# A change to a kernel

A Trainium2 kernel in Tile. Each change is traced through the code before it is run; then its result is given, and at the end why.

## The inputs

From the reference program:

~~~python
D_MODEL = 2048
BATCH = 1
SEQ = 256
DEPTH = 1
N_MEM = 256
RET_HEADS = 8
RET_QK_DIM = 128
RET_V_DIM = 256
D_RET_QK = RET_HEADS * RET_QK_DIM
D_RET_V = RET_HEADS * RET_V_DIM
RET_CHUNK = 128
RNN_WIDTH = D_MODEL
RNN_BLOCKS = 16
RNN_BLOCK = RNN_WIDTH // RNN_BLOCKS
RNN_CONV = 4
RG_C = 8.0
XA_HEADS = 4
XA_HEAD_DIM = D_MODEL // XA_HEADS
D_FF = 5632
FFN_CONV = 3
ROPE_BASE = 10000.0
NORM_EPS = 1e-6
GN_EPS = 1e-5
MAX_POS_OFFSET = 1024
kernel_name = "hybrid_retention_rglru_gated_merge"
~~~

The reference program's inputs, by name, type and shape:

~~~text
x: float32 [1, 256, 2048]
mem: float32 [1, 256, 2048]
positions: int32 [1, 256]
norm_mix_w: float32 [1, 2048]
w_in: float32 [1, 2048, 14336]
ret_gn_w: float32 [1, 2048]
rnn_conv_w: float32 [1, 4, 2048]
rnn_conv_b: float32 [1, 2048]
rg_w_a: float32 [1, 16, 128, 128]
rg_b_a: float32 [1, 2048]
rg_w_x: float32 [1, 16, 128, 128]
rg_b_x: float32 [1, 2048]
rg_lambda: float32 [1, 2048]
w_proj_ret: float32 [1, 2048, 2048]
w_proj_rnn: float32 [1, 2048, 2048]
w_mix_out: float32 [1, 2048, 2048]
norm_xa_w: float32 [1, 2048]
norm_mem_w: float32 [1, 2048]
xa_w_q: float32 [1, 2048, 2048]
xa_w_k: float32 [1, 2048, 2048]
xa_w_v: float32 [1, 2048, 2048]
xa_w_o: float32 [1, 2048, 2048]
norm_ffn_w: float32 [1, 2048]
ffn_w_up: float32 [1, 2048, 11264]
ffn_conv_w: float32 [1, 3, 11264]
ffn_conv_b: float32 [1, 11264]
ffn_w_down: float32 [1, 5632, 2048]
final_norm_w: float32 [2048]
~~~

## The kernel

This version passes the check below.

~~~python
from contextlib import ExitStack
import numpy as np
import concourse.bass as bass
import concourse.tile as tile
from concourse import mybir
from concourse._compat import with_exitstack
F32 = mybir.dt.float32
F32R = mybir.dt.float32r
I32 = mybir.dt.int32
AF = mybir.ActivationFunctionType
ALU = mybir.AluOpType
AX = mybir.AxisListType
P = 128
D = 2048
S = 256
NT = D // P
HEADS = 8
DK = 128
DV = 256
XH = 4
XD = D // XH
FF = 5632
NF = FF // P
BW = 512
KC = 4
KH = 2
RAW_BUFS = 3
PART_BUFS = 6
AHEAD = 2
WARM = 8
URGENT = 5
EPS = 1e-6
GN_EPS = 1e-5
FF_PARTS = [4, 4, 3]
O_Q, O_K, O_V, O_G = 0, 1024, 2048, 4096
O_XR, O_YR, O_GA, O_GB = 6144, 8192, 10240, 12288
C_ID, C_INVF, C_SIGN, C_DEC = 0, 128, 129, 130
C_WIDTH = 130 + HEADS * S
def constants():
    c = np.zeros((P, C_WIDTH), np.float32)
    c[:, C_ID : C_ID + P] = np.eye(P, dtype=np.float32)
    half = DK // 2
    inv = np.float32(10000.0) ** (
        -np.arange(half, dtype=np.float32) * np.float32(2.0) / np.float32(DK)
    )
    c[:, C_INVF] = np.concatenate([inv, inv])
    c[:, C_SIGN] = np.where(np.arange(P) < half, 1.0, -1.0)
    rel = np.arange(S, dtype=np.float64)[None, :] - np.arange(P, dtype=np.float64)[:, None]
    for h in range(HEADS):
        lg = np.log1p(-(2.0 ** (-5.0 - h)))
        dec = np.where(rel >= 0, np.exp(lg * np.maximum(rel, 0.0)), 0.0) * DK**-0.5
        c[:, C_DEC + h * S : C_DEC + (h + 1) * S] = dec
    return c
@with_exitstack
def hybrid_layer(
    ctx: ExitStack,
    tc: tile.TileContext,
    x: bass.AP,
    mem: bass.AP,
    positions: bass.AP,
    w_in: bass.AP,
    rg_w_a: bass.AP,
    rg_w_x: bass.AP,
    w_proj_ret: bass.AP,
    w_proj_rnn: bass.AP,
    w_mix_out: bass.AP,
    xa_w_q: bass.AP,
    xa_w_k: bass.AP,
    xa_w_v: bass.AP,
    xa_w_o: bass.AP,
    ffn_w_up: bass.AP,
    ffn_w_down: bass.AP,
    final_norm_w: bass.AP,
    consts: bass.AP,
    x_t: bass.AP,
    mem_t: bass.AP,
    by_feature: bass.AP,
    out: bass.AP,
):
    nc = tc.nc
    act, dve, pe, pool, sp = nc.scalar, nc.vector, nc.tensor, nc.gpsimd, nc.sync
    cp = ctx.enter_context(tc.tile_pool(name="cp", bufs=1))
    wp = ctx.enter_context(tc.tile_pool(name="wp", bufs=2))
    bp = ctx.enter_context(tc.tile_pool(name="bp", bufs=27))
    tp = ctx.enter_context(tc.tile_pool(name="tp", bufs=10))
    sp_ = ctx.enter_context(tc.tile_pool(name="sp", bufs=2))
    pm = ctx.enter_context(tc.tile_pool(name="pm", bufs=3, space=bass.MemoryType.PSUM))
    px = ctx.enter_context(tc.tile_pool(name="px", bufs=2, space=bass.MemoryType.PSUM))
    count = [0]
    def nm(s):
        count[0] += 1
        return f"{s}_{count[0]}"
    def big(shape, dt=F32, s="b"):
        return bp.tile(shape, dt, tag="big", name=nm(s))
    def tmp(s="t"):
        return tp.tile([P, 2, S], F32, tag="tmp", name=nm(s))
    def acc():
        return pm.tile([P, 2, BW], F32, tag="acc", name=nm("acc"))
    def small(shape=(P, 2, S)):
        return px.tile(list(shape), F32, tag="sm", name=nm("sm"))
    def load_rows(src, c, cs=slice(0, BW), t=None):
        if t is None:
            t = big([P, 2, BW], s="nat")
        rows = src[0].rearrange("(t p) d -> p t d", p=P)
        sp.dma_start(out=t[:, :, cs], in_=rows[:, :, c * BW + cs.start : c * BW + cs.stop])
        return t
    NF2 = 2 * NF
    pa = cp.tile([P, P], F32, name="pa")
    pb = cp.tile([P, 80], F32, name="pb")
    pf = cp.tile([P, 4, NF2], F32, name="pf")
    act.dma_start(out=pa[:, 0:16], in_=by_feature[:, 0:16])
    cid = cp.tile([P, C_DEC], F32, name="cid")
    ident = cid[:, C_ID : C_ID + P]
    invf = cid[:, C_INVF : C_INVF + 1]
    sign = cid[:, C_SIGN : C_SIGN + 1]
    ones = cp.tile([P, P], F32, name="ones")
    dve.memset(ones, 1.0)
    mhalf = cp.tile([P, 8], F32, name="mhalf")
    dve.memset(mhalf, -0.5)
    early = sp_.tile([P, 1], F32, tag="pt3", bufs=2, name="early")
    act.activation(early, ones[:, 0:1], AF.Identity, scale=ones[:, 1:2])
    warm = px.tile([P, 2, S], F32, tag="sm", name="warm")
    for _ in range(WARM):
        pe.matmul(warm[:, 0, 0:P], ones, ones, start=True, stop=True)
    w0 = w_in[0]
    plan = []
    for g in range(2):
        for c in (O_Q, O_K):
            plan += [(w0, 0, NT, c + g * BW), (w0, 0, NT, O_V + g * 1024 + (c == O_K) * BW)]
        plan += [(w0, 0, NT, O_G + g * 1024 + b * BW) for b in range(2)]
    for b in range(4):
        plan += [(w0, 0, NT, c + b * BW) for c in (O_XR, O_YR)]
    for c, w in ((O_GB, w_proj_rnn[0]), (O_GA, w_proj_ret[0])):
        for b in range(4):
            plan += [(w0, 0, NT, c + b * BW), (w, 0, NT, b * BW)]
    plan += [(w_mix_out[0], 0, NT, b * BW) for b in range(4)]
    plan += [(w, 0, NT, b * BW) for b in range(4) for w in (xa_w_k[0], xa_w_q[0])]
    plan += [(w, 0, NT, b * BW) for w in (xa_w_v[0], xa_w_o[0]) for b in range(4)]
    b0 = 0
    for nb_ in FF_PARTS:
        for b in range(b0, b0 + nb_):
            plan += [(ffn_w_up[0], 0, NT, c + b * BW) for c in (0, FF)]
        plan += [(ffn_w_down[0], b0 * BW, 4 * nb_, b * BW) for b in range(4)]
        b0 += nb_
    stream = [(w, row + k * P, c) for w, row, nk, c in plan for k in range(0, nk, KC)]
    ahead, taken, gemms = [], [0], [0]
    xin = []
    def load_x(n):
        while len(xin) < n:
            t = big([P, 2, BW], s="nat")
            rows = x[0].rearrange("(t p) d -> p t d", p=P)
            c = len(xin) * BW
            act.dma_start(out=t, in_=rows[:, :, c : c + BW])
            xin.append(t)
    def prefetch(n):
        while len(ahead) < n and taken[0] < len(stream):
            w, row, c = stream[taken[0]]
            taken[0] += 1
            raw = wp.tile([P, KC, BW], F32, tag="raw", bufs=RAW_BUFS, name=nm("raw"))
            src = w[row : row + KC * P, c : c + BW].rearrange("(k p) n -> p k n", p=P)
            first = taken[0] == 1
            if taken[0] <= 4:
                xs.load(2 * taken[0] - 1)
            for a, b in ((0, 1), (1, 2), (2, 4)) if first else ((0, 2), (2, 4)) if taken[0] <= 3 else ((0, 4),):
                sp.dma_start(out=raw[:, a:b, :], in_=src[:, a:b, :])
                if a == 0 and taken[0] <= 4:
                    xs.load(2 * taken[0])
            if first:
                sp.dma_start(out=pa[:, 16:P], in_=by_feature[:, 16:P])
                sp.dma_start(out=cid, in_=consts[:, 0:C_DEC])
                sp.dma_start(out=pb, in_=by_feature[:, P : P + 80])
                sp.dma_start(out=pf.rearrange("p a n -> p (a n)"), in_=by_feature[:, P + 80 :])
            parts = []
            for k in range(0, KC, KH):
                if taken[0] <= 4:
                    xs[2 * (taken[0] - 1) + k // KH]
                hi = wp.tile([P, KH, BW], F32R, tag="hi", bufs=PART_BUFS, name=nm("hi"))
                lo = wp.tile([P, KH, BW], F32R, tag="lo", bufs=PART_BUFS, name=nm("lo"))
                for cs in (slice(k, k + 1), slice(k + 1, k + 2)) if first and k == 0 else (slice(k, k + KH),):
                    ds = slice(cs.start - k, cs.stop - k)
                    if first and k == 0:
                        dve.tensor_copy(hi[:, ds], raw[:, cs, :])
                    else:
                        act.copy(hi[:, ds], raw[:, cs, :])
                    dve.tensor_tensor(
                        out=lo[:, ds], in0=raw[:, cs, :], in1=hi[:, ds].bitcast(F32), op=ALU.subtract
                    )
                parts.append((hi, lo))
            ahead.append(((row, c), parts))
            if taken[0] >= 4:
                load_x(min(4, 2 * (taken[0] - 3)))
    pending, step = [], [0]
    def later(n, fn):
        pending.append((step[0] + n + 1, fn))
    def chunks(nk, w, row, c):
        w_, row_, nk_, c_ = plan[gemms[0]]
        assert (row_, nk_, c_) == (row, nk, c) and w_.tensor is w.tensor, (gemms[0], row, nk, c)
        gemms[0] += 1
        for k in range(0, nk, KC):
            prefetch(1)
            (r_, c_), parts = ahead.pop(0)
            assert (r_, c_) == (row + k * P, c)
            prefetch(AHEAD)
            yield k, parts
            step[0] += 1
            due = [p for p in pending if p[0] <= step[0]]
            pending[:] = [p for p in pending if p[0] > step[0]]
            for _, fn in due:
                fn()
    def gemm_t(w, row, st, nk, col):
        accs = [acc(), acc()]
        first = gemms[0] == 0
        phase = 0
        for k0, parts in chunks(nk, w, row, col):
            last = k0 + KC >= nk
            tiles = [(kk, j) for j in range(2) for kk in range(KC)]
            if first and k0 == 0:
                runs = [[(t, pr, kk, j) for t in (0, 1)] for pr in range(2) for kk in range(KC) for j in range(2)]
            elif last:
                runs = [[(t, pr, kk, j) for kk, j in tiles] for pr in range(2) for t in (1 - pr, pr)]
            else:
                runs = [[(t, pr, kk, j) for pr in range(2) for kk, j in tiles] for t in (phase, 1 - phase)]
                phase = 1 - phase
            for i, run in enumerate(runs):
                for t, pr, kk, j in run:
                    k = k0 + kk
                    sx = st[k // 2][:, k % 2, :]
                    part = parts[kk // KH][t][:, kk % KH, (2 * pr + j) * P : (2 * pr + j + 1) * P]
                    a = accs[pr][:, j, :]
                    if t == 1:
                        a, sx = a[:, S:BW], sx[:, 0:S]
                    pe.matmul(
                        a, part, sx, start=k == 0 and t == 0, stop=k == nk - 1 and t == 0, skip_group_check=True
                    )
                if i + 1 == len(runs) // 2 and not last:
                    st[(k0 + KC) // 2 + 1]
        return accs
    def products_n(o, sx, hi, lo, tt, start, stop):
        h = sx[:, tt * P : (tt + 1) * P]
        l = sx[:, S + tt * P : S + (tt + 1) * P]
        pe.matmul(o, h, hi, start=start, stop=False)
        pe.matmul(o, l, hi, start=False, stop=False)
        pe.matmul(o, h, lo, start=False, stop=stop)
    def gemm_n(w, row, st, nk, col):
        a = acc()
        for k0, parts in chunks(nk, w, row, col):
            for tt in range(2):
                for kk in range(KC):
                    k = k0 + kk
                    hi, lo = (t[:, kk % KH, :] for t in parts[kk // KH])
                    products_n(a[:, tt, :], st[k // 2][:, k % 2, :], hi, lo, tt, k == 0, k == nk - 1)
        return a
    def product(o, l, r, start, stop):
        for i, (a, b) in enumerate(((l[0], r[0]), (l[0], r[1]), (l[1], r[0]))):
            pe.matmul(o, a, b, start=start and i == 0, stop=stop and i == 2, skip_group_check=True)
    def halves(t, j, cs=slice(0, S)):
        return t[:, j, cs], t[:, j, S + cs.start : S + cs.stop]
    def transposed(rows):
        for k in range(0, rows.shape[2], 2 * P):
            t = small()
            for j in range(2):
                for tt in range(2):
                    pe.transpose(
                        t[:, j, tt * P : (tt + 1) * P], rows[:, tt, k + j * P : k + (j + 1) * P], ident
                    )
            yield t
    def joined(a, s="j"):
        c = tmp("c")
        o = tmp(s)
        with tc.high_priority(URGENT):
            act.copy(c, a[:, :, S:BW])
            dve.tensor_tensor(out=o, in0=a[:, :, 0:S], in1=c, op=ALU.add)
        return o
    def split_pair(src, scale=None):
        t = big([P, 2, BW], F32R, s="s")
        if scale is None:
            act.copy(t[:, :, 0:S], src)
            dve.tensor_tensor(out=t[:, :, S:BW], in0=src, in1=t[:, :, 0:S].bitcast(F32), op=ALU.subtract)
        else:
            act.mul(t[:, :, 0:S], src, scale)
            dve.scalar_tensor_tensor(
                out=t[:, :, S:BW], in0=src, scalar=scale, in1=t[:, :, 0:S].bitcast(F32),
                op0=ALU.mult, op1=ALU.subtract,
            )
        return t
    def split_rows(a, r):
        hi, lo = (big([P, 2, BW], F32R, s="v") for _ in range(2))
        for tt in range(2):
            c = r[:, tt : tt + 1]
            act.mul(hi[:, tt, :], a[:, tt, :], c)
            dve.scalar_tensor_tensor(
                out=lo[:, tt, :], in0=a[:, tt, :], scalar=c, in1=hi[:, tt, :].bitcast(F32),
                op0=ALU.mult, op1=ALU.subtract,
            )
        return hi, lo
    def split_cols(src, wcol):
        t = big([P, 2, BW], F32R, s="s")
        for j in range(2):
            act.activation(t[:, j, 0:S], src[:, j, :], AF.Identity, scale=wcol(j))
            dve.scalar_tensor_tensor(
                out=t[:, j, S:BW], in0=src[:, j, :], scalar=wcol(j), in1=t[:, j, 0:S].bitcast(F32),
                op0=ALU.mult, op1=ALU.subtract,
            )
        return t
    half_rs0 = cp.tile([P, 2], F32, name="half_rs0")
    def col(t, base):
        return lambda i: t[:, base + i : base + i + 1]
    p_mix, p_cb = col(pa, 0), col(pa, 80)
    def p_cw(i, t):
        return pa[:, 16 + i * 16 + t : 17 + i * 16 + t]
    p_xa, p_mem, p_ffn = (col(pb, b) for b in (32, 48, 64))
    def spread_tokens(r):
        diag = tmp("diag")
        bc = small((P, S))
        for tt in range(2):
            dve.tensor_scalar_mul(diag[:, 0, tt * P : (tt + 1) * P], ident, r[:, tt : tt + 1])
            pe.matmul(
                bc[:, tt * P : (tt + 1) * P], ones, diag[:, 0, tt * P : (tt + 1) * P], start=True, stop=True
            )
        act.copy(rsb, bc)
    def rsqrt_small(ap, n, scale, eps):
        v = sp_.tile([P, n], F32, tag="rv", bufs=4, name=nm("rv"))
        dve.tensor_scalar(out=v, in0=ap, scalar1=scale, scalar2=eps, op0=ALU.mult, op1=ALU.add)
        o = sp_.tile([P, n], F32, tag="ro", bufs=5, name=nm("ro"))
        pool.tensor_tensor(out=o, in0=v, in1=mhalf[:, 0:n], op=ALU.pow)
        return o
    class Pairs(list):
        def __init__(self, src, wcol):
            self.src, self.wcol, self.raw = src, wcol, []
        def load(self, n):
            while len(self.raw) < n:
                k2 = len(self.raw)
                t = tmp("xt")
                src = self.src[:, 2 * k2 : 2 * k2 + 2, :]
                if k2 == 0 and self is xs:
                    sp.dma_start(out=t[:, 0, :], in_=src[:, 0, :])
                    act.dma_start(out=t[:, 1, :], in_=src[:, 1, :])
                else:
                    sp.dma_start(out=t, in_=src)
                self.raw.append(t)
        def __getitem__(self, i):
            while len(self) <= i:
                k2 = len(self)
                self.load(min(NT // 2, k2 + 3))
                self.append(split_cols(self.raw[k2], lambda j: self.wcol(2 * k2 + j)))
            return list.__getitem__(self, i)
    xs = Pairs(x_t, p_mix)
    qacc = gemm_t(w0, 0, xs, NT, O_Q)
    posi = big([P, S], I32, s="posi")
    sp.dma_start(out=posi, in_=positions[0].partition_broadcast(P))
    def rms(rows, pin=False):
        ss = sp_.tile([P, 2, 4], F32, tag="ss0", name=nm("ss"))
        for c in range(4):
            for tt in range(2):
                junk = tp.tile([P, BW], F32, tag="tmp", name=nm("junk"))
                i = act.activation(junk, rows[c][:, tt, :], AF.Square, accum_out=ss[:, tt, c : c + 1])
                if pin:
                    tc.keep_in_program_order(i)
        var = sp_.tile([P, 2], F32, tag="var", name=nm("var"))
        dve.tensor_reduce(out=var, in_=ss, axis=AX.X, op=ALU.add)
        return rsqrt_small(var, 2, 1.0 / D, EPS)
    rs0 = rms(xin, pin=True)
    dve.tensor_scalar_mul(half_rs0, rs0, 0.5)
    rsb = cp.tile([P, S], F32, name="rsb")
    rsb2 = rsb[:, None, :].to_broadcast([P, 2, S])
    def scaled(a, s):
        z = joined(a, s)
        dve.tensor_tensor(out=z, in0=z, in1=rsb2, op=ALU.mult)
        return z
    half_gn = pb[:, 16:32]
    dve.tensor_scalar_mul(half_gn, half_gn, 0.5)
    cos = cp.tile([P, S], F32, name="cos")
    sin = cp.tile([P, S], F32, name="sin")
    TWO_PI = 2.0 * np.pi
    C1 = 6.28125
    C2 = float(np.float32(np.round((TWO_PI - C1) * 2.0**17) / 2.0**17))
    C3 = TWO_PI - C1 - C2
    MAGIC = 12582912.0
    def tables():
        spread_tokens(rs0)
        ang, turns, red = (tmp("rot")[:, 0, :] for _ in range(3))
        dve.tensor_copy(ang, posi)
        dve.tensor_scalar_mul(ang, ang, invf)
        dve.tensor_scalar(out=turns, in0=ang, scalar1=1.0 / TWO_PI, scalar2=MAGIC, op0=ALU.mult, op1=ALU.add)
        dve.tensor_scalar_add(turns, turns, -MAGIC)
        dve.scalar_tensor_tensor(out=red, in0=turns, scalar=-C1, in1=ang, op0=ALU.mult, op1=ALU.add)
        dve.scalar_tensor_tensor(out=red, in0=turns, scalar=-C2, in1=red, op0=ALU.mult, op1=ALU.add)
        dve.scalar_tensor_tensor(out=red, in0=turns, scalar=-C3, in1=red, op0=ALU.mult, op1=ALU.add)
        dve.tensor_scalar(out=red, in0=red, scalar1=3.1415925, scalar2=-3.1415925, op0=ALU.min, op1=ALU.max)
        act.activation(sin, red, AF.Sin)
        dve.scalar_tensor_tensor(out=ang, in0=red, scalar=-1.0, in1=red, op0=ALU.mult, op1=ALU.max)
        dve.tensor_scalar(out=ang, in0=ang, scalar1=-1.0, scalar2=float(np.pi / 2), op0=ALU.mult, op1=ALU.add)
        act.activation(cos, ang, AF.Sin)
        dve.scalar_tensor_tensor(out=sin, in0=sin, scalar=sign, in1=rsb, op0=ALU.mult, op1=ALU.mult)
        dve.tensor_tensor(out=cos, in0=cos, in1=rsb, op=ALU.mult)
    later(1, tables)
    def rotated(a):
        o = []
        cb = cos[:, None, :].to_broadcast([P, 2, S])
        for pr in range(2):
            q = joined(a[pr], "q")
            ta, tb = tmp("ta"), tmp("tb")
            dve.tensor_tensor(out=ta, in0=q, in1=cb, op=ALU.mult)
            for lo_, hi_ in ((0, 64), (64, 128)):
                dve.tensor_tensor(
                    out=tb[lo_:hi_], in0=q[64 - lo_ : 128 - lo_],
                    in1=sin[64 - lo_ : 128 - lo_, None, :].to_broadcast([64, 2, S]), op=ALU.mult,
                )
            dve.tensor_add(ta, ta, tb)
            o.append(split_pair(ta))
        return o
    ret = []
    def finish_head(g, hh, raw):
        for t in transposed(raw):
            ret.append(split_cols(t, lambda j: half_gn[:, g * 8 + hh * 2 + j : g * 8 + hh * 2 + j + 1]))
    def retain(g, qr, kr, vs, dec, gates):
        stats = sp_.tile([P, 8, 2], F32, tag="mv", name=nm("mv"))
        raws = []
        def scores(hh):
            sc = small((P, 384))
            k, q = kr[hh // 2], qr[hh // 2]
            product(sc[:, 0:S], halves(k, hh % 2, slice(0, P)), halves(q, hh % 2), True, True)
            late = slice(P, S)
            product(sc[:, S : S + P], halves(k, hh % 2, late), halves(q, hh % 2, late), True, True)
            pr_ = tp.tile([P, 384], F32, tag="pret", bufs=2, name=nm("pret"))
            dve.tensor_tensor(out=pr_[:, 0:S], in0=sc[:, 0:S], in1=dec[:, hh, :], op=ALU.mult)
            dve.tensor_tensor(out=pr_[:, S:384], in0=sc[:, S:384], in1=dec[:, hh, 0:P], op=ALU.mult)
            phi, plo = (tp.tile([P, 384], F32R, tag="tmp", name=nm("ps")) for _ in range(2))
            act.copy(phi, pr_)
            dve.tensor_tensor(out=plo, in0=pr_, in1=phi.bitcast(F32), op=ALU.subtract)
            later(0, lambda: values(hh, phi, plo))
        def values(hh, phi, plo):
            vc = slice((hh % 2) * DV, (hh % 2 + 1) * DV)
            v0, v1 = ([t[:, tt, vc] for t in vs[hh // 2]] for tt in range(2))
            p0, p1, p2 = ([t[:, c * P : (c + 1) * P] for t in (phi, plo)] for c in range(3))
            ro = small()
            product(ro[:, 0, :], p0, v0, True, True)
            product(ro[:, 1, :], p1, v0, True, False)
            product(ro[:, 1, :], p2, v1, False, True)
            bn = sp_.tile([P, 2, 6], F32, tag="bn", name=nm("bn"))
            rc = tmp("rc")
            act.copy(rc, ro)
            for tt in range(2):
                dve.bn_stats(out=bn[:, tt, :], in_=rc[:, tt, :])
                dve.bn_aggr(out=stats[:, 2 * hh + tt, :], in_=bn[:, tt, :])
            raws.append(rc)
            if hh == 3:
                normalise()
        def normalise():
            rstd = rsqrt_small(stats[:, :, 1], 8, 1.0, GN_EPS).rearrange("p (h t) -> p h t", t=2)
            for tt in range(2):
                dve.tensor_scalar_mul(rstd[:, :, tt], rstd[:, :, tt], rs0[:, tt : tt + 1])
            for hh in range(4):
                for tt in range(2):
                    y = raws[hh][:, tt, :]
                    dve.scalar_tensor_tensor(
                        out=y, in0=y, scalar=stats[:, 2 * hh + tt, 0:1],
                        in1=gates[hh // 2][:, tt, (hh % 2) * DV : (hh % 2 + 1) * DV],
                        op0=ALU.subtract, op1=ALU.mult,
                    )
                    act.mul(y, y, rstd[:, hh, tt : tt + 1])
                later(1 + hh // 2, lambda hh=hh: finish_head(g, hh, raws[hh]))
        for hh in range(4):
            later(hh, lambda hh=hh: scores(hh))
    for g in range(2):
        dec = big([P, 4, S], s="dec")
        vs, turned = [], []
        for b, o in enumerate((O_Q, O_K)):
            a = qacc if g == b == 0 else gemm_t(w0, 0, xs, NT, o + g * BW)
            if b == 0:
                sp.dma_start(
                    out=dec,
                    in_=consts[:, C_DEC + g * 4 * S : C_DEC + (g + 1) * 4 * S].rearrange("p (h s) -> p h s", s=S),
                )
            if g > 0:
                turned.append(rotated(a))
            v = gemm_n(w0, 0, xs, NT, O_V + g * 1024 + b * BW)
            if g == 0:
                turned.append(rotated(a))
            vs.append(split_rows(v, rs0))
        qr, kr = turned
        gates = []
        for b in range(2):
            a = gemm_n(w0, 0, xs, NT, O_G + g * 1024 + b * BW)
            t = big([P, 2, BW], s="gate")
            for tt in range(2):
                act.activation(t[:, tt, :], a[:, tt, :], AF.Tanh, scale=half_rs0[:, tt : tt + 1])
            dve.scalar_tensor_tensor(out=t, in0=t, scalar=1.0, in1=a, op0=ALU.add, op1=ALU.mult)
            gates.append(t)
        retain(g, qr, kr, vs, dec, gates)
    lam = pb[:, 0:16]
    def sm16(s):
        return cp.tile([P, 16], F32, name=s)
    lt = tmp("lt")
    l_abs, l_z, l_s, l_s2, l_p = (lt[:, 0, 16 * i : 16 * i + 16] for i in range(5))
    dve.scalar_tensor_tensor(out=l_abs, in0=lam, scalar=-1.0, in1=lam, op0=ALU.mult, op1=ALU.max)
    act.activation(l_z, l_abs, AF.Exp, scale=-1.0)
    dve.tensor_scalar_add(l_s, l_z, 2.0)
    dve.reciprocal(l_s, l_s)
    dve.tensor_mul(l_s, l_s, l_z)
    dve.tensor_mul(l_s2, l_s, l_s)
    dve.memset(l_p, 2.0 / 17.0)
    for i in range(7, -1, -1):
        dve.tensor_mul(l_p, l_p, l_s2)
        dve.tensor_scalar_add(l_p, l_p, 2.0 / (2 * i + 1))
    dve.tensor_mul(l_p, l_p, l_s)
    dve.tensor_scalar(out=l_z, in0=lam, scalar1=-1.0, scalar2=0.0, op0=ALU.mult, op1=ALU.max)
    dve.tensor_add(l_p, l_p, l_z)
    half_c, neg_half_c, half_ba, half_bx = (sm16(f"h{i}") for i in range(4))
    dve.tensor_scalar_mul(half_c, l_p, 4.0)
    dve.tensor_scalar_mul(neg_half_c, l_p, -4.0)
    dve.tensor_scalar_mul(half_ba, pa[:, 96:112], 0.5)
    dve.tensor_scalar_mul(half_bx, pa[:, 112:128], 0.5)
    K0 = float(np.sqrt(2.0 / np.pi))
    rnn = []
    def recur(b, rgw, xr, gl):
        aa, tt_, ti = big([P, 4, S], s="aa"), big([P, 4, S], s="tt"), big([P, 4, S], s="ti")
        for j in range(4):
            t = 4 * b + j
            c1 = slice(t, t + 1)
            gp = small()
            for i in range(2):
                pe.matmul(gp[:, i, :], rgw[:, i, j, :], xr[:, j, :], start=True, stop=True)
            tr = tp.tile([P, S], F32, tag="tr", bufs=2, name=nm("tr"))
            act.activation(tr, gp[:, 0, :], AF.Tanh, scale=0.5, bias=half_ba[:, c1])
            act.activation(ti[:, j, :], gp[:, 1, :], AF.Tanh, scale=0.5, bias=half_bx[:, c1])
            act.activation(aa[:, j, :], tr, AF.Exp, scale=neg_half_c[:, c1], bias=neg_half_c[:, c1])
            act.activation(tt_[:, j, :], tr, AF.Tanh, scale=half_c[:, c1], bias=half_c[:, c1])
        for pr in range(2):
            cs = slice(2 * pr, 2 * pr + 2)
            a2 = tmp("a2")
            dve.tensor_tensor(out=a2, in0=aa[:, cs, :], in1=aa[:, cs, :], op=ALU.mult)
            dve.scalar_tensor_tensor(
                out=tt_[:, cs, :], in0=a2, scalar=1.0, in1=tt_[:, cs, :], op0=ALU.add, op1=ALU.mult
            )
        act.activation(tt_, tt_, AF.Sqrt, scale=0.25)
        dve.scalar_tensor_tensor(out=ti, in0=ti, scalar=1.0, in1=xr, op0=ALU.add, op1=ALU.mult)
        dve.tensor_tensor(out=ti, in0=ti, in1=tt_, op=ALU.mult)
        for j in range(4):
            dve.tensor_tensor_scan(
                out=xr[:, j, :], data0=aa[:, j, :], data1=ti[:, j, :], initial=0.0, op0=ALU.mult, op1=ALU.add
            )
        for pr in range(2):
            o = tmp("rn")
            cs = slice(2 * pr, 2 * pr + 2)
            dve.tensor_tensor(out=o, in0=xr[:, cs, :], in1=gl[:, cs, :], op=ALU.mult)
            rnn.append(split_pair(o, 0.5))
    for b in range(4):
        rgw = big([P, 2, 4, P], s="rgw")
        for i, src in enumerate((rg_w_a, rg_w_x)):
            sp.dma_start(out=rgw[:, i], in_=src[0, 4 * b : 4 * b + 4].rearrange("g i j -> i g j"))
        xr = big([P, 4, S], s="xr")
        for pr, a in enumerate(gemm_t(w0, 0, xs, NT, O_XR + b * BW)):
            z = scaled(a, "xz")
            for j in range(2):
                t = 4 * b + 2 * pr + j
                y = xr[:, 2 * pr + j, :]
                act.activation(y, z[:, j, :], AF.Identity, scale=p_cw(3, t), bias=p_cb(t))
                for s in range(1, 4):
                    dve.scalar_tensor_tensor(
                        out=y[:, s:S], in0=z[:, j, 0 : S - s], scalar=p_cw(3 - s, t), in1=y[:, s:S],
                        op0=ALU.mult, op1=ALU.add,
                    )
        gl = big([P, 4, S], s="gl")
        for pr, a in enumerate(gemm_t(w0, 0, xs, NT, O_YR + b * BW)):
            y = scaled(a, "yz")
            y2, th = tmp("y2"), tmp("yt")
            act.activation(y2, y, AF.Square)
            dve.tensor_scalar(out=y2, in0=y2, scalar1=0.044715 * K0, scalar2=K0, op0=ALU.mult, op1=ALU.add)
            dve.tensor_tensor(out=y2, in0=y2, in1=y, op=ALU.mult)
            act.activation(th, y2, AF.Tanh)
            dve.scalar_tensor_tensor(
                out=gl[:, 2 * pr : 2 * pr + 2, :], in0=th, scalar=1.0, in1=y, op0=ALU.add, op1=ALU.mult
            )
        later(0, lambda a=(b, rgw, xr, gl): recur(*a))
    def gated(c0, w, st, b, o):
        a = gemm_n(w0, 0, xs, NT, c0 + b * BW)
        t = tp.tile([P, 2, BW], F32, tag="sig", bufs=2, name=nm("sig"))
        for tt in range(2):
            act.activation(t[:, tt, :], a[:, tt, :], AF.Tanh, scale=half_rs0[:, tt : tt + 1])
        z = gemm_n(w, 0, st, NT, b * BW)
        dve.scalar_tensor_tensor(out=o, in0=t, scalar=1.0, in1=z, op0=ALU.add, op1=ALU.mult)
        return o
    merged = []
    def turn_merged(m, pr):
        for t in transposed(m[:, :, pr * S : (pr + 1) * S]):
            merged.append(split_pair(t, 0.5))
    mb = [gated(O_GB, w_proj_rnn[0], rnn, b, big([P, 2, BW], s="mb")) for b in range(4)]
    for b in range(4):
        m = gated(O_GA, w_proj_ret[0], ret, b, big([P, 2, BW], s="m"))
        dve.tensor_add(m, m, mb[b])
        for pr in range(2):
            later(pr, lambda m=m, pr=pr: turn_merged(m, pr))
    hrow = [load_rows(x, c) for c in range(4)]
    mnat = [load_rows(mem, c) for c in range(4)]
    ms = Pairs(mem_t, p_mem)
    def residual(w, st, out, wcol, steps=None):
        ss = sp_.tile([P, 2, 4], F32, tag="ss0", name=nm("ss"))
        for b in range(4):
            if steps:
                steps(b)
            h = hrow[b]
            dve.tensor_add(h, h, gemm_n(w, 0, st, NT, b * BW))
            squares(h, ss, b)
            for pr in range(2):
                later(pr, lambda b=b, pr=pr: turn(b, pr, out, wcol))
        return ss
    def turn(b, pr, out, wcol):
        for t in transposed(hrow[b][:, :, pr * S : (pr + 1) * S]):
            out.append(split_cols(t, lambda j: wcol(4 * b + 2 * pr + j)))
    def squares(y, ss, i):
        for tt in range(2):
            square(y[:, tt, :], ss[:, tt, i : i + 1])
    def square(y, o):
        junk = tp.tile([P, BW], F32, tag="tmp", name=nm("junk"))
        act.activation(junk[:, 0 : y.shape[1]], y, AF.Square, accum_out=o)
    def rstd_rows(ss):
        var = sp_.tile([P, 2], F32, tag="var", name=nm("var"))
        dve.tensor_reduce(out=var, in_=ss, axis=AX.X, op=ALU.add)
        return rsqrt_small(var, 2, 1.0 / D, EPS)
    rsms = []
    def memory_steps(b):
        if b == 1:
            rsms.append(rms(mnat))
            later(3, lambda: spread_tokens(rsms[0]))
        if b == 3:
            ms.load(2)
            later(0, lambda: ms[0])
            later(1, lambda: ms[1])
    h1s = []
    ss1 = residual(w_mix_out[0], merged, h1s, p_xa, memory_steps)
    lscale = sp_.tile([P, 2], F32, tag="ls", name="lscale")
    dve.tensor_scalar_mul(lscale, rstd_rows(ss1), float(XD**-0.5))
    pTs, done = [], [0]
    def softmax(q, k):
        lg = small()
        for tt in range(2):
            for i in range(4):
                product(
                    lg[:, tt, :], halves(q[i // 2], i % 2, slice(tt * P, (tt + 1) * P)),
                    halves(k[i // 2], i % 2), i == 0, i == 3,
                )
        mx, nb, sm, rsm = (sp_.tile([P, 2], F32, tag=f"sx{i}", name=nm("sx")) for i in range(4))
        dve.tensor_reduce(out=mx, in_=lg, axis=AX.X, op=ALU.max)
        dve.scalar_tensor_tensor(out=nb, in0=mx, scalar=-1.0, in1=lscale, op0=ALU.mult, op1=ALU.mult)
        pr_ = tmp("prob")
        for tt in range(2):
            c1 = slice(tt, tt + 1)
            act.activation(
                pr_[:, tt, :], lg[:, tt, :], AF.Exp, scale=lscale[:, c1], bias=nb[:, c1], accum_out=sm[:, c1]
            )
        dve.reciprocal(rsm, sm)
        for tt in range(2):
            dve.tensor_scalar_mul(pr_[:, tt, :], pr_[:, tt, :], rsm[:, tt : tt + 1])
        later(1, lambda: transpose_probs(pr_))
    def transpose_probs(pr_):
        t = small()
        for kt in range(2):
            for tt in range(2):
                pe.transpose(t[:, kt, tt * P : (tt + 1) * P], pr_[:, tt, kt * P : (kt + 1) * P], ident)
        if done[0] == len(pTs):
            two = tp.tile([P, 2, BW], F32, tag="sig", bufs=2, name=nm("pT"))
            pTs.extend(two[:, i, :].rearrange("p (k s) -> p k s", s=S) for i in range(2))
        pT = pTs[done[0]]
        done[0] += 1
        act.copy(pT, t)
    for b in range(XH):
        ks = []
        for a in gemm_t(xa_w_k[0], 0, ms, NT, b * BW):
            z = joined(a, "kz")
            dve.tensor_tensor(out=z, in0=z, in1=rsb2, op=ALU.mult)
            ks.append(split_pair(z))
        qs = [split_pair(joined(a, "qz")) for a in gemm_t(xa_w_q[0], 0, h1s, NT, b * BW)]
        later(0, lambda a=(qs, ks): softmax(*a))
    osp = []
    def attend(b, v):
        phi, plo = (tp.tile([P, 2, S], F32R, tag="tmp", name=nm("ps")) for _ in range(2))
        act.copy(phi, pTs[b])
        dve.tensor_tensor(out=plo, in0=pTs[b], in1=phi.bitcast(F32), op=ALU.subtract)
        for pr in range(2):
            o = small()
            for j in range(2):
                cs = slice((2 * pr + j) * P, (2 * pr + j + 1) * P)
                for kt in range(2):
                    product(
                        o[:, j, :], [t[:, kt, cs] for t in v], (phi[:, kt, :], plo[:, kt, :]), kt == 0, kt == 1
                    )
            oc = tmp("oc")
            act.copy(oc, o)
            osp.append(split_pair(oc))
    for b in range(XH):
        v = split_rows(gemm_n(xa_w_v[0], 0, ms, NT, b * BW), rsms[0])
        later(0, lambda b=b, v=v: attend(b, v))
    h2s = []
    ss2 = residual(xa_w_o[0], osp, h2s, p_ffn)
    rs2 = rstd_rows(ss2)
    later(1, lambda: spread_tokens(rs2))
    def conv_up(c0, b, dst):
        for pr, a in enumerate(gemm_t(ffn_w_up[0], 0, h2s, NT, c0 + b * BW)):
            z = scaled(a, "uz")
            for j in range(2):
                t = c0 // P + 4 * b + 2 * pr + j
                y = dst[:, 2 * pr + j, :]
                act.activation(y, z[:, j, :], AF.Identity, scale=pf[:, 2, t : t + 1], bias=pf[:, 3, t : t + 1])
                for s in range(1, 3):
                    dve.scalar_tensor_tensor(
                        out=y[:, s:S], in0=z[:, j, 0 : S - s], scalar=pf[:, 2 - s, t : t + 1], in1=y[:, s:S],
                        op0=ALU.mult, op1=ALU.add,
                    )
    def down(b0, hid, b, final):
        n = len(hid) * 2
        h = hrow[b]
        if not final or b < 3:
            a = gemm_n(ffn_w_down[0], b0 * BW, hid, n, b * BW)
            dve.tensor_add(h, h, a)
            if final:
                finish(b)
            return
        accs = [acc(), acc()]
        parts = [p for _, ps in chunks(n, ffn_w_down[0], b0 * BW, b * BW) for p in ps]
        for tt in range(2):
            for c in range(2):
                cs = slice(c * S, (c + 1) * S)
                for k in range(n):
                    hi, lo = (t[:, k % KH, cs] for t in parts[k // KH])
                    products_n(accs[c][:, tt, 0:S], hid[k // 2][:, k % 2, :], hi, lo, tt, k == 0, k == n - 1)
                y = h[:, tt, cs]
                dve.tensor_add(y, y, accs[c][:, tt, 0:S])
                junk = tp.tile([P, S], F32, tag="tr", bufs=2, name=nm("junk"))
                dve.scalar_tensor_tensor(
                    out=junk, in0=y, scalar=1.0, in1=y, op0=ALU.mult, op1=ALU.mult,
                    accum_out=ss3[:, tt, b + c : b + c + 1],
                )
            part = sp_.tile([P, 1], F32, tag="pt3", bufs=2, name=nm("pt3"))
            dve.tensor_reduce(out=part, in_=ss3[:, tt, 0:4], axis=AX.X, op=ALU.add)
            dve.tensor_scalar(out=part, in0=part, scalar1=1.0 / D, scalar2=EPS, op0=ALU.mult, op1=ALU.add)
            r = rsqrt_small(ss3[:, tt, 4:5], 1, 1.0 / D, part)
            for c in (3, 0, 1, 2):
                y = hrow[c][:, tt, :]
                if c == 3:
                    dve.scalar_tensor_tensor(
                        out=y, in0=y, scalar=r, in1=wfin[1][:, 1, :], op0=ALU.mult, op1=ALU.mult
                    )
                elif c == 1:
                    dve.tensor_scalar_mul(y, y, r)
                else:
                    act.mul(y, y, r)
                queue = act if c == 2 else sp
                queue.dma_start(out=out[0, tt * P : (tt + 1) * P, c * BW : (c + 1) * BW], in_=y)
    ss3 = sp_.tile([P, 2, 5], F32, tag="ss3", bufs=1, name="ss3")
    def finish(b):
        for tt in range(2):
            y = hrow[b][:, tt, :]
            square(y, ss3[:, tt, b : b + 1])
            dve.tensor_tensor(out=y, in0=y, in1=wfin[b // 2][:, b % 2, :], op=ALU.mult)
    b0 = 0
    for part, nb_ in enumerate(FF_PARTS):
        final = part == len(FF_PARTS) - 1
        hid = []
        for b in range(b0, b0 + nb_):
            gt, vl = big([P, 4, S], s="fg"), big([P, 4, S], s="fv")
            conv_up(0, b, gt)
            conv_up(FF, b, vl)
            for pr in range(2):
                cs = slice(2 * pr, 2 * pr + 2)
                th, o = tmp("ft"), tmp("fo")
                act.activation(th, gt[:, cs, :], AF.Tanh, scale=0.5)
                dve.scalar_tensor_tensor(out=o, in0=th, scalar=1.0, in1=gt[:, cs, :], op0=ALU.add, op1=ALU.mult)
                dve.tensor_tensor(out=o, in0=o, in1=vl[:, cs, :], op=ALU.mult)
                hid.append(split_pair(o, 0.5))
        if final:
            wfin = []
            for i in range(2):
                t = big([P, 2, BW], s="wf")
                sp.dma_start(
                    out=t.rearrange("p a n -> p (a n)"),
                    in_=final_norm_w[i * 1024 : (i + 1) * 1024].partition_broadcast(P),
                )
                wfin.append(t)
        for b in range(4):
            down(b0, hid, b, final)
        b0 += nb_
_INS = [
    "x", "mem", "positions", "w_in", "rg_w_a", "rg_w_x", "w_proj_ret", "w_proj_rnn", "w_mix_out",
    "xa_w_q", "xa_w_k", "xa_w_v", "xa_w_o", "ffn_w_up", "ffn_w_down", "final_norm_w",
]
_BY_FEATURE = [
    "norm_mix_w", "rnn_conv_w", "rnn_conv_b", "rg_b_a", "rg_b_x",
    "rg_lambda", "ret_gn_w", "norm_xa_w", "norm_mem_w", "norm_ffn_w", "ffn_conv_w", "ffn_conv_b",
]
def kernel(**inputs):
    import concourse.bacc as bacc
    from concourse.bass_utils import run_bass_kernel_spmd
    nc = bacc.Bacc("TRN2", target_bir_lowering=False, num_devices=1, dynamic_dma_scratch_size=1024)
    arrays, args = {}, []
    given = {name: np.ascontiguousarray(inputs[name]) for name in _INS}
    given["consts"] = constants()
    for name in ("x", "mem"):
        by_feature = given[name][0].T.reshape(NT, P, S)
        given[name + "_t"] = np.ascontiguousarray(by_feature.transpose(1, 0, 2))
    columns = [np.asarray(inputs[name]).reshape(-1, P).T for name in _BY_FEATURE]
    given["by_feature"] = np.ascontiguousarray(np.concatenate(columns, axis=1))
    for name, a in given.items():
        arrays[f"in_{name}"] = a
        args.append(
            nc.dram_tensor(f"in_{name}", a.shape, mybir.dt.from_np(a.dtype), kind="ExternalInput").ap()
        )
    args.append(nc.dram_tensor("out_0", (1, S, D), F32, kind="ExternalOutput").ap())
    with tile.TileContext(nc) as tc:
        hybrid_layer(tc, *args)
    res = run_bass_kernel_spmd(nc, [arrays], core_ids=[0])
    return res.results[0]["out_0"]
~~~

## The check

Each version is built for the chip and then run in the instruction-level simulator with its race detector on. The run must end, and the outputs must be finite and agree with the reference within bounds. A version can fail by a data race, a semaphore race, a deadlock, NaN or inf, wrong values, a read of memory that it has not written, or a refusal by the build. The simulator fills memory that was never written with NaN and refuses most reads of bytes that still belong to an earlier tile. Tile gives a tile its slot at its first write; tiles of one tag take their slots in the order in which the code first writes them, while other ready work may be reordered; a deadlock over slots is found when the kernel is built.

## Change 1, to the kernel above

~~~diff
--- before.py
+++ after.py
@@ -163,11 +163,14 @@
                 xs.load(2 * taken[0] - 1)
             for a, b in ((0, 1), (1, 2), (2, 4)) if first else ((0, 2), (2, 4)) if taken[0] <= 3 else ((0, 4),):
                 sp.dma_start(out=raw[:, a:b, :], in_=src[:, a:b, :])
-                if a == 0 and taken[0] <= 4:
+                if first and a == 0:
+                    sp.dma_start(out=xs.rest[0], in_=xs.rest[1])
+                elif first and a == 1 or a == 0 and taken[0] <= 4:
                     xs.load(2 * taken[0])
-            if first:
+            if taken[0] == 5:
+                sp.dma_start(out=cid, in_=consts[:, 0:C_DEC])
                 sp.dma_start(out=pa[:, 16:P], in_=by_feature[:, 16:P])
-                sp.dma_start(out=cid, in_=consts[:, 0:C_DEC])
+            if taken[0] == 7:
                 sp.dma_start(out=pb, in_=by_feature[:, P : P + 80])
                 sp.dma_start(out=pf.rearrange("p a n -> p (a n)"), in_=by_feature[:, P + 80 :])
             parts = []
@@ -334,7 +337,7 @@
                 src = self.src[:, 2 * k2 : 2 * k2 + 2, :]
                 if k2 == 0 and self is xs:
                     sp.dma_start(out=t[:, 0, :], in_=src[:, 0, :])
-                    act.dma_start(out=t[:, 1, :], in_=src[:, 1, :])
+                    self.rest = (t[:, 1, :], src[:, 1, :])
                 else:
                     sp.dma_start(out=t, in_=src)
                 self.raw.append(t)
@@ -345,7 +348,7 @@
                 self.append(split_cols(self.raw[k2], lambda j: self.wcol(2 * k2 + j)))
             return list.__getitem__(self, i)
     xs = Pairs(x_t, p_mix)
-    qacc = gemm_t(w0, 0, xs, NT, O_Q)
+    qjoin = [joined(t, "q") for t in gemm_t(w0, 0, xs, NT, O_Q)]
     posi = big([P, S], I32, s="posi")
     sp.dma_start(out=posi, in_=positions[0].partition_broadcast(P))
     def rms(rows, pin=False):
@@ -394,11 +397,11 @@
         dve.scalar_tensor_tensor(out=sin, in0=sin, scalar=sign, in1=rsb, op0=ALU.mult, op1=ALU.mult)
         dve.tensor_tensor(out=cos, in0=cos, in1=rsb, op=ALU.mult)
     later(1, tables)
-    def rotated(a):
+    def rotated(qs_):
         o = []
         cb = cos[:, None, :].to_broadcast([P, 2, S])
         for pr in range(2):
-            q = joined(a[pr], "q")
+            q = qs_[pr]
             ta, tb = tmp("ta"), tmp("tb")
             dve.tensor_tensor(out=ta, in0=q, in1=cb, op=ALU.mult)
             for lo_, hi_ in ((0, 64), (64, 128)):
@@ -466,7 +469,7 @@
         dec = big([P, 4, S], s="dec")
         vs, turned = [], []
         for b, o in enumerate((O_Q, O_K)):
-            a = qacc if g == b == 0 else gemm_t(w0, 0, xs, NT, o + g * BW)
+            a = qjoin if g == b == 0 else [joined(t, "q") for t in gemm_t(w0, 0, xs, NT, o + g * BW)]
             if b == 0:
                 sp.dma_start(
                     out=dec,
~~~

### Trace

1. The diff, hunk by hunk.
 - `prefetch`, DMA loop: for the first raw tile, after piece `a == 0` it issues `xs.rest[0] <- xs.rest[1]`; `xs.load(2)` moves to after piece `a == 1`. Tag "tmp", sp queue.
 - `prefetch`, constants: `cid` and `pa[:, 16:P]` are loaded at `taken[0] == 5` and `pb` and `pf` at `taken[0] == 7`; formerly all four at `first`. All are "cp" tiles, `bufs=1`.
 - `Pairs.load`: the act-queue DMA of `t[:, 1, :]` becomes a stored pair `self.rest`.
 - `qacc` becomes `qjoin`: two `joined` calls straight after the first gemm. Tags "acc" (PSUM, 3) and "tmp" (10).
 - `rotated` takes joined tiles instead of accumulators.
 - The loop over `g` passes joined tiles, `[P, 2, S]` each.

2. First hunk and `Pairs.load`. Is `xs.rest` set before it is used, and is every half of the first tile written? At `taken[0] == 1`, `xs.load(1)` runs before the loop. It makes k2 = 0, writes `t[:, 0, :]`, sets `self.rest` and appends. Piece (0, 1) has `a == 0` and `first`, so the rest DMA writes `t[:, 1, :]`. Piece (1, 2) has `a == 1`, so `xs.load(2)` runs. Piece (2, 4) does nothing more. The first `split_cols` reading the tile comes from `xs[0]` in the `parts` loop, after both writes. At `taken[0] == 2`, `xs.load(3)` precedes the loop and `xs.load(4)` follows `a == 0`; the same pattern gives 5 and 6, then 7 and 8. All eight pairs are loaded. Closed: both halves of tile 0 are written earlier in code order, and Tile tracks read-after-write on them.

3. How far does the counter get, and when? `plan[0]` has nk = 16 and KC = 4, so the first `gemm_t` runs four chunks.
 - k = 0: `prefetch(1)` gives taken = 1; the pop leaves `ahead` empty; `prefetch(AHEAD)` with AHEAD = 2 gives taken = 2, 3.
 - k = 4: `prefetch(1)` finds 2 entries; the pop leaves 1; taken = 4.
 - k = 8: taken = 5.
 - k = 12: taken = 6.

 The gemm ends with taken[0] = 6 and two entries in `ahead`. The value 7 is reached only in chunk k = 0 of the next gemm in the plan, the V gemm inside the loop `for g in range(2)`.

4. Who reads `cid` and `pa[:, 16:P]`? They are loaded at taken = 5, during chunk k = 8 of the first gemm. `ident`, `invf` and `sign` are first read in `tables`. That is registered by `later(1, tables)` when step = 4, so it is due at step 6, inside the V gemm. `pa` columns from 16 up are read at `half_ba`, `half_bx`, `p_cw` and `p_cb`, all after the retention loop. `split_cols` with `p_mix` reads `pa[:, 0:16]`, loaded by the untouched act DMA at the start. Every one of these reads follows its write in code order.

5. Who reads `pb` and `pf`? `pf` is read in `conv_up`, far later. `lam = pb[:, 0:16]` follows the retention loop. One reader remains: `half_gn = pb[:, 16:32]` with `dve.tensor_scalar_mul(half_gn, half_gn, 0.5)`. Does it come before or after the DMA? It stands at the outer level of `hybrid_layer`, after `rms(xin, pin=True)` and `scaled`, and before `def tables` and the `g` loop. It is therefore traced when taken[0] = 6. The only write of `pb` in the code is `sp.dma_start(out=pb, in_=by_feature[:, P : P + 80])`, now under `if taken[0] == 7`, which is traced in the V gemm. So the multiply reads columns 16 to 31 of `pb` before any instruction has written them.

6. Could scheduling put the DMA first? Tile derives dependences from the order of accesses in the code. The multiply writes `pb[:, 16:32]` and the DMA, traced later, writes the same bytes, so a write-after-write edge holds the DMA behind the multiply. Reordering of ready work cannot invert that. The pool "cp" has one slot for this name and no earlier occupant that would have put data there. The bytes hold the simulator's NaN fill or are refused as unwritten. Nothing closes the suspicion.

7. What would follow if that read were let through? The DMA would overwrite the NaN result with the raw group-norm weights, so `finish_head` would scale by the weight rather than half of it, and the retention branch would be doubled. That is a second, later consequence of the same order.

8. The joined hunks. PSUM: the two "acc" tiles of the Q gemm are now read by `joined` at once and released, which lowers pressure on the three slots. Slots of "tmp": order c, q, c, q, then eight `junk` tiles from `rms`, then `diag` and three `rot` tiles in `tables`, then `ta`, `tb`. The two q tiles stay held until `rotated`, leaving eight slots. `junk` has no reader, `diag` is released after its matmul, and the three `rot` tiles end with `cos`. None of these waits on q, so no cycle forms. For K at g = 0 the same two slots are held over one V gemm. `rotated` uses `qs_[pr]` with shape [P, 2, S], as before. The operands of `joined` are unchanged: act copies one PSUM half to SBUF, and the add takes one PSUM input and one SBUF input, within the Trainium skill's PSUM page limit of one PSUM tensor input per VectorE instruction.

9. Weighing. The x-pair reshuffle, the `cid` move and the joined tiles all close. The `pb` move does not: the multiply at `half_gn` runs with taken at 6 while its data is fetched at 7, on every schedule. The doubled weights would come only after that. The forecast is that the version stops on a read of `pb[:, 16:32]`, memory nothing has yet written.

Verdict before the run: it reads memory that it has not written, or goes out of bounds (chance of passing: 3 in 100).

### Result

The version read memory that it had not written, or went out of bounds.

~~~text
RuntimeError: Attempt to read data for sbuf tensor pb_77 (id: 7) accessed memory that's uninitialized
~~~

## Trying a fix

Step 5 found this fault: `pb_77` is the tile `pb`, and the uninitialized read is the multiply on `half_gn`, traced at `taken[0]` = 6 before the load at 7. The multiply must follow that load and precede `finish_head`; the end of `tables` does both and keeps the later load.

~~~diff
--- before.py
+++ after.py
@@ -372,5 +372,4 @@
         return z
     half_gn = pb[:, 16:32]
-    dve.tensor_scalar_mul(half_gn, half_gn, 0.5)
     cos = cp.tile([P, S], F32, name="cos")
     sin = cp.tile([P, S], F32, name="sin")
@@ -397,4 +396,5 @@
         dve.scalar_tensor_tensor(out=sin, in0=sin, scalar=sign, in1=rsb, op0=ALU.mult, op1=ALU.mult)
         dve.tensor_tensor(out=cos, in0=cos, in1=rsb, op=ALU.mult)
+        dve.tensor_scalar_mul(half_gn, half_gn, 0.5)
     later(1, tables)
     def rotated(qs_):
~~~

`tables` runs at step 6, after the V gemm has brought `taken[0]` to 8, so the `pb` load precedes the multiply, which runs once. `finish_head` comes only after `retain`. The patch adds no tile. At `rotated` for g = 1, three `rc`, two `ps`, two q, `ta` and `tb` make nine of ten "tmp" slots. That fits, so a pass is likely. Chance of passing: 90 in 100.

The patched version passed the check.

The pass confirms that the multiply at the end of `tables` reads a loaded `pb`; the patched version was not run on a chip. The patch cures the fault and gives up no part of the change: `pb` and `pf` still load at seven. The start of `tables` would serve as well. The pass also bears out that the "tmp" slots suffice, but no run tested the x-pair, `cid` and joined hunks alone.

## Why change 1 failed

The deciding rule is Tile's: a write must precede the read in code order, since Tile takes dependences from that order. Before the change the load stood under `if first`, at `taken[0] == 1`, and the top-level multiply relied on that early place.

A chip would be harmed too, by the code (not run): the later DMA overwrites the scaled columns, so `finish_head` scales by twice the right factor.

The trace in hindsight. The forecast was right. Steps 3, 5 and 6 decided it.

Step 2 is loose in "the same pattern gives 5 and 6, then 7 and 8": those are the arguments of the calls made, but the calls load nothing. `xs[0]` and `xs[1]` call `self.load(min(NT // 2, k2 + 3))`, which brings the count to 3 and then 4 pairs already at `taken[0] == 1`; the explicit loads at 2, 3 and 4 find them done, and all eight are loaded by the end of `taken[0] == 3`. The conclusion stands.

Step 5 is inexact in "One reader remains" and "The only write of `pb` in the code". `p_xa`, `p_mem` and `p_ffn` read `pb` too, and `finish_head` reads `half_gn`, all traced after the load at seven; and the in-place multiply itself writes `pb[:, 16:32]`, as step 6 says. The multiply is still the only early reader, and the DMA is the only write that brings in data.

The doubled weights of step 7 are absent from the patched version, where the multiply follows the load. Its pass settles, for the simulator and for the hunks taken together, the doubts about the x pairs, `cid` and the joined tiles.

To carry over. When a constant load is moved later in a prefetch stream, find the first read of every slice of that tile, including in-place scaling at top level, and count the stream's position when that read is traced.
